# A change to a kernel

A Trainium2 kernel in Tile. Each change is traced through the code before it is run; then its result is given, and at the end why.

## The inputs

From the reference program:

~~~python
D_MODEL = 1024
BATCH = 1
SEQ = 256
DEPTH = 2
DEC_BATCH = 1
DEC_SEQ = 512
PAST_LEN = 128
N_MIXERS = 2
N_A_LAYERS = (DEPTH + 1) // 2
N_B_LAYERS = DEPTH // 2
HEAD_DIM = 64
ROPE_THETA = 10000.0
RMS_EPS = 1e-6
BLOCK = 128
A_HEADS = D_MODEL // HEAD_DIM
A_KV_HEADS = A_HEADS // 4
A_GROUP = A_HEADS // A_KV_HEADS
A_Q_DIM = A_HEADS * HEAD_DIM
A_KV_DIM = A_KV_HEADS * HEAD_DIM
A_IN_DIM = A_Q_DIM + 2 * A_KV_DIM
WINDOW = 128
A_SPAN = BLOCK + 2 * WINDOW
B_HEADS = D_MODEL // (2 * HEAD_DIM)
B_QK_DIM = B_HEADS * 2 * HEAD_DIM
B_V_DIM = B_HEADS * 2 * HEAD_DIM
B_IN_DIM = 2 * B_QK_DIM + B_V_DIM
D_FF = int(math.ceil(8 * D_MODEL / 3 / 256) * 256)
kernel_name = "hybrid_swa_sink_diffattn_encoder"
_drawn_inputs = setup_inputs
def setup_inputs(seed: int = 0) -> dict:
    key = jax.random.key(seed)
    ks = jax.random.split(key, 20)
    f32 = jnp.float32
    def w(k, shape, fan_in):
        return jax.random.normal(k, shape, f32) * (fan_in ** -0.5)
    def gain(k, shape):
        return 1.0 + 0.05 * jax.random.normal(k, shape, f32)
    return {
        "x_prompt": jax.random.normal(ks[0], (BATCH, SEQ, D_MODEL), f32),
        "x_sample": jax.random.normal(ks[1], (DEC_BATCH, DEC_SEQ, D_MODEL), f32),
        "norm_mix_pre": gain(ks[2], (DEPTH, D_MODEL)),
        "norm_mix_post": gain(ks[3], (DEPTH, D_MODEL)),
        "norm_ffn_pre": gain(ks[4], (DEPTH, D_MODEL)),
        "norm_ffn_post": gain(ks[5], (DEPTH, D_MODEL)),
        "a_w_in": w(ks[6], (N_A_LAYERS, D_MODEL, A_IN_DIM), D_MODEL),
        "a_w_o": w(ks[7], (N_A_LAYERS, A_Q_DIM, D_MODEL), A_Q_DIM),
        "a_sinks": jax.random.normal(ks[8], (N_A_LAYERS, A_HEADS), f32),
        "b_w_in": w(ks[9], (N_B_LAYERS, D_MODEL, B_IN_DIM), D_MODEL),
        "b_w_o": w(ks[10], (N_B_LAYERS, B_V_DIM, D_MODEL), B_V_DIM),
        "b_lambda_q1": 0.1 * jax.random.normal(ks[11], (N_B_LAYERS, HEAD_DIM), f32),
        "b_lambda_k1": 0.1 * jax.random.normal(ks[12], (N_B_LAYERS, HEAD_DIM), f32),
        "b_lambda_q2": 0.1 * jax.random.normal(ks[13], (N_B_LAYERS, HEAD_DIM), f32),
        "b_lambda_k2": 0.1 * jax.random.normal(ks[14], (N_B_LAYERS, HEAD_DIM), f32),
        "b_subln": gain(ks[15], (N_B_LAYERS, 2 * HEAD_DIM)),
        "ffn_w_gate_up": w(ks[16], (DEPTH, D_MODEL, 2 * D_FF), D_MODEL),
        "ffn_w_down": w(ks[17], (DEPTH, D_FF, D_MODEL), D_FF),
    }
def setup_inputs(seed=0):
    import zlib
    import numpy as np
    out = dict(_drawn_inputs(seed))
    spreads = {}
    factors = {'a_sinks': 8.0, 'b_lambda_k2': 3.644}
    for name, (base, spread) in spreads.items():
        noise = np.random.default_rng([zlib.crc32(name.encode()), seed]).standard_normal(out[name].shape)
        drawn = base * np.exp(spread * noise) if base else spread * noise
        out[name] = __import__('jax').numpy.asarray(drawn.astype(out[name].dtype))
    for name, factor in factors.items():
        out[name] = (out[name] * factor).astype(out[name].dtype)
    return out
~~~

## The kernel

This version passes the check below. Parts that the changes do not touch are left out, as marked.

~~~python
import math
from contextlib import ExitStack
import concourse.bass as bass
import concourse.tile as tile
from concourse import mybir
from concourse._compat import with_exitstack
from concourse.masks import make_identity
F32 = mybir.dt.float32
F32R = mybir.dt.float32r
BF16 = mybir.dt.bfloat16
AF = mybir.ActivationFunctionType
ALU = mybir.AluOpType
AX = mybir.AxisListType
PSUM = bass.MemoryType.PSUM
P = 128
D = 1024
KT = D // P
HD = 64
DFF = 2816
NCH = DFF // P
NPAIR = NCH // 2
DOWN = ("b11", "t1", "t2", "b22", "t3", "t4")
# ... lines 23 to 29 stand in the diff
HALF = 384
EPS = 1e-6
MASK = -3.0e38
V_HEADS = (2, 3, 3)
LAMBDA_INIT = 0.8 - 0.6 * math.exp(-0.3)
def a_fill():
    out = [("kv", 0, 0), ("kv", 1, 0), ("kv", 2, 0), ("q", 0, 0), ("kv", 3, 0), ("kv", 4, 0), ("kv", 5, 0)]
    out += [("q", 1, 0), ("q", 0, 1), ("q", 1, 1)]
    out += [("q", 2, 0), ("q", 3, 0), ("k", 8, 0), ("q", 2, 1), ("q", 3, 1), ("k", 8, 1)]
    for g in (2, 3):
        out += [("q", f, half) for half in range(2) for f in (2 * g, 2 * g + 1)]
    return out
def a_items():
# ... lines 43 to 45 left out
    out += [(3, t, j) for t in range(2, NT) for j in range(4)]
    marks = ((0, 7.0), (6, 9.7), (24, 13.0), (48, 18.2), (80, 24))
    at = [p + (q - p) * i / (n - m) for (m, p), (n, q) in zip(marks, marks[1:]) for i in range(n - m)]
    return out, at
def b_fill():
    qk = lambda hs, halves, kinds: [(kind, h, i) for i in halves for h in hs for kind in kinds]
    v = lambda g: [("v", g, t) for t in range(NT)]
# ... lines 53 to 92 left out
):
    nc = tc.nc
    const = ctx.enter_context(tc.tile_pool(name="const", bufs=1))
    dram = ctx.enter_context(tc.tile_pool(name="dram", bufs=1, space=bass.MemoryType.DRAM))
    xpool = ctx.enter_context(tc.tile_pool(name="xpool", bufs=2))
    wpool = ctx.enter_context(tc.tile_pool(name="wpool", bufs=6))
    gpool = ctx.enter_context(tc.tile_pool(name="gpool", bufs=1))
    hpool = ctx.enter_context(tc.tile_pool(name="hpool", bufs=1))
    scr = ctx.enter_context(tc.tile_pool(name="scr", bufs=3))
    small = ctx.enter_context(tc.tile_pool(name="small", bufs=8))
    ps = ctx.enter_context(tc.tile_pool(name="ps", bufs=8, space=PSUM))
    def bank(name):
        return ps.tile([P, 512], F32, tag="ps", name=name)
    ident = const.tile([P, P], F32, name="ident")
# ... lines 107 to 110 left out
    early = early_stack.enter_context(tc.tile_pool(name="early", bufs=1, side="right", reuse_waits="tile"))
    mask = early.tile([P, 3 * P], F32, name="mask")
    nc.gpsimd.memset(mask, 0.0)
    for at, step, mult in ((0, 1, -1), (2 * P, -1, 1)):
# ... lines 115 to 152 left out
    raw_src, units = [], []
    def plain(src, n):
# ... lines 155 to 160 left out
    for n2 in range(2):
        for i in range(4):
            plain(wo[0, n2, i], 1024)
    def ffn_units(layer):
        for c in range(AHEAD):
            plain(wgu[layer, c, 0], 1024)
        for c in range(NCH):
            gate = len(raw_src)
            if c >= AHEAD:
                units.append(("gate", gate, 1024))
            raw_src.append((wgu[layer, c, 0], 1024, "w"))
            up = len(raw_src)
            raw_src.append((wgu[layer, c, 1], 1024, "y" if c > 1 else "w"))
            units.extend([("t32", (gate, up), 1024), ("t14", (gate, up), 1024)])
        for kind, quarter, home in (
                ("plain", (1, 0), "w"), ("b11", (0, 0), "tt"), ("t1", (0, 1), "rb"), ("t2", (1, 1), "w"),
                ("b22", (1, 1), "w"), ("t3", (1, 0), "w"), ("t4", None, None)):
            for g in range(NGRP):
                n = 512 * min(2, NPAIR - 2 * g)
                units.append((kind, len(raw_src) if quarter else g, n))
                if quarter:
                    raw_src.append((wd[layer, quarter[0], quarter[1], g, :, :n], n, home))
    ffn_units(0)
    seen = set()
    for kind, n, _ in b_fill():
        if (kind, n) in seen:
            continue
        seen.add((kind, n))
        if kind == "v":
            for i in range(4 if V_HEADS[n] == 3 else 2):
                w = 2 * HALF if V_HEADS[n] == 3 else D
                plain(wbv[n, i, :, :w], w)
        else:
            plain(wb[n, "qk".index(kind)], D)
    for n2 in range(2):
        for i in range(4):
# ... lines 197 to 203 stand in the diff
        with ExitStack() as after:
            if dpool[0] is not None:
                after.enter_context(tc.issue_after(state["load"].ins))
            state["load"] = nc.sync.dma_start(out=dst, in_=src)
    def fetch(upto=None):
        while state["dma"] < (len(raw_src) if upto is None else upto):
            i = state["dma"]
            src, n, home = raw_src[i]
            if upto is None and (state[home] >= RAW[home] or home in quarters and dpool[0] is None):
                break
            if RAW["w"] <= i < 4:
                raw = first.tile([P, 768], F32, name=f"wraw{i}")
            elif home == "y":
                raw = new_y(f"wraw{i}")
            elif home in quarters:
                small_one = n < 1024
                raw = dpool[0].tile(
                    [P, n], F32, tag=home + "s" * small_one, name=f"{home}{i}", bufs=1 if small_one else NPAIR // 2)
            else:
                raw = wpool.tile([P, 1024], F32, tag="wraw", name=f"wraw{i}", bufs=RAW["w"])
            if not RAW["w"] <= i < 4:
                state[home] += 1
            load(raw[:, :n], src)
            raws[i] = raw
            state["dma"] += 1
    def two_parts(hi, lo, src):
        state["raw_hi"] = nc.scalar.copy(out=hi, in_=src)
        state["raw_lo"] = nc.vector.tensor_tensor(out=lo, in0=src, in1=hi.bitcast(F32), op=ALU.subtract)
    def prepare(upto):
        while state["split"] < min(upto, len(units)):
            i = state["split"]
            kind, r, n = units[i]
            if kind != "t4":
                fetch((r[1] if kind in ("t32", "t14") else r) + 1)
            hi = wpool.tile([P, 1024], F32R, tag="whi", name=f"whi{i}", bufs=RING)
            lo = wpool.tile([P, 1024], F32R, tag="wlo", name=f"wlo{i}", bufs=RING)
            if kind in ("plain", "gate"):
                src = raws[r]
            elif kind == "t14":
                src = raws[r[0]]
            elif kind in DOWN:
                raw = raws[r][:, :n] if kind != "t4" else None
                if kind in ("b11", "t1"):
                    home = raw_src[r][2]
                    quarters[home].append(raw)
                    raws.pop(r)
                    state[home] -= 1
                tt = quarters["tt"][0] if kind not in ("b11", "b22") else None
                rb = quarters["rb"][0] if kind in ("b22", "t3") else None
                if kind in ("t1", "t2"):
                    nc.vector.tensor_tensor(out=tt, in0=raw, in1=tt, op=ALU.subtract)
                src = {"b11": raw, "b22": raw, "t3": rb}.get(kind, tt)
            else:
                g, u = (raws[j] for j in r)
                b11, b21, b12, b22 = g[:, :512], g[:, 512:], u[:, :512], u[:, 512:]
                both = xpool.tile([P, 1024], F32R, tag="x", name=f"b22{i}")
                b22s[i] = both[:, :512], both[:, 512:]
                two_parts(*b22s[i], b22)
                nc.vector.tensor_tensor(out=b11, in0=b12, in1=b11, op=ALU.subtract)
                nc.vector.tensor_tensor(out=b12, in0=b12, in1=b22, op=ALU.subtract)
                nc.vector.tensor_tensor(out=b22, in0=b22, in1=b11, op=ALU.subtract)
# ... lines 265 to 270 stand in the diff
                two_parts(hi[:, :n], lo[:, :n], src[:, :n])
            if kind == "b22":
                nc.vector.tensor_tensor(out=rb, in0=rb, in1=raw, op=ALU.subtract)
            elif kind == "t3":
                nc.vector.tensor_tensor(out=tt, in0=raw, in1=tt, op=ALU.subtract)
            if kind in DOWN:
                if kind in ("t1", "t2", "t3", "t4"):
                    quarters["tt"].append(quarters["tt"].pop(0))
                if kind in ("b22", "t3"):
                    quarters["rb"].append(quarters["rb"].pop(0))
                if kind == "t4":
                    quarters["tt"].pop()
                if kind == "t3":
                    quarters["rb"].pop()
            parts[i] = hi, lo
            state["split"] += 1
            if kind in ("plain", "t14", "t2", "b22", "t3"):
                for j in r if kind == "t14" else (r,):
                    raws.pop(j)
                    if not RAW["w"] <= j < 4:
                        state[raw_src[j][2]] -= 1
            fetch()
    def take(n):
        i = state["used"]
        state["used"] += n
# ... lines 296 to 302 stand in the diff
    def product_steps(out, pairs, start=True, stop=True, more=False):
        last = len(pairs) - 1
        def step(i):
# ... lines 306 to 312 stand in the diff
            s()
    def releasing(steps, n, keep=0):
        out = []
        for i, s in enumerate(steps):
            out.append(s)
            if (i + 1) % (len(steps) // n) == 0:
                live = n - 1 - i // (len(steps) // n)
                if live >= keep:
                    out.append(lambda live=live: free(live))
        return out
    def weave(a, b):
        na, nb = len(a), len(b)
        ia = ib = 0
        while ia < na or ib < nb:
# ... lines 327 to 329 left out
            else:
                b[ib]()
                ib += 1
    def placed(a, at, b):
        out = []
        for i in range(len(b) + 1):
            out += [s for s, k in zip(a, at) if k == i] + b[i:i + 1]
        return out
    def rstd(ss, eps, name):
        w = ss.shape[1]
        r = small.tile([P, 8], F32, tag="rstd", name=f"rstd_{name}")
        state["rstd"] = nc.scalar.activation(out=r[:, :w], in_=ss, func=AF.Identity, bias=eps)
        nc.gpsimd.tensor_tensor(out=r[:, :w], in0=r[:, :w], in1=mhalf[:, :w], op=ALU.pow)
# ... lines 343 to 349 stand in the diff
    def new_y(name):
        return scr.tile([P, D], F32, tag="y", name=f"y_{name}")
    def gain(src, tag, name):
        g = gpool.tile([P, D], F32, tag=tag, name=f"{tag}{name}")
        nc.sync.dma_start(out=g, in_=src.partition_broadcast(P))
        return g
    h_hi = [hpool.tile([P, KT, HALF], F32R, name=f"hhi{i}") for i in range(2)]
    h_lo = [hpool.tile([P, KT, HALF], F32R, name=f"hlo{i}") for i in range(2)]
    def htile(t, k):
        half, at = t // 3, (t % 3) * P
        return h_hi[half][:, k, at:at + P], h_lo[half][:, k, at:at + P]
    x_in = [xp[t * P:(t + 1) * P, :] if t < 2 else xs[(t - 2) * P:(t - 1) * P, :] for t in range(NT)]
    x_out = [yp[t * P:(t + 1) * P, :] if t < 2 else ys[(t - 2) * P:(t - 1) * P, :] for t in range(NT)]
    x_at = [x_in]
    for i in range(3):
        x_at.append([dram.tile([P, D], F32, name=f"xd{i}_{t}") for t in range(NT)])
    x_at.append(x_out)
    def load_x(sub, t):
        x = xpool.tile([P, D], F32, tag="x", name=f"x{sub}_{t}")
        nc.sync.dma_start(out=x, in_=x_at[sub][t])
        return x
    def transposes(src, t, name, scale=None):
        half, at = t // 3, (t % 3) * P
        def step(b):
            tp = bank(f"tp_{name}_{b}")
            for j in range(4):
                k = 4 * b + j
                nc.tensor.transpose(tp[:, j * P:(j + 1) * P], src[:, k * P:(k + 1) * P], ident)
            v = tp.rearrange("p (k n) -> p k n", k=4)
            h4 = h_hi[half][:, 4 * b:4 * b + 4, at:at + P]
            l4 = h_lo[half][:, 4 * b:4 * b + 4, at:at + P]
            if scale is None:
                split(h4, l4, v)
            else:
                nc.scalar.activation(out=h4, in_=v, func=AF.Copy, scale=scale)
# ... lines 385 to 397 stand in the diff
        if t < 3:
            for b in range(2):
                tp = turn(b)
                split(*into(0, b), v4(tp))
                nc.scalar.copy(out=o[t][:, b * 512:(b + 1) * 512], in_=tp)
            return
        a11, a12 = o[t - 3][:, :512], o[t - 3][:, 512:]
        s1, a22, s3, s2 = o[t][:, :512], o[t][:, 512:], src[:, :512], src[:, 512:]
        tp1, tp0 = turn(1), turn(0)
        nc.scalar.copy(out=a22, in_=tp1)
        split(*into(1, 1), v4(tp1))
        nc.vector.tensor_tensor(out=s1, in0=tp0, in1=a22, op=ALU.add)
        nc.vector.tensor_tensor(out=s3, in0=tp0, in1=a11, op=ALU.subtract)
        nc.vector.tensor_tensor(out=s2, in0=s1, in1=a11, op=ALU.subtract)
# ... lines 412 to 419 stand in the diff
        def stage_a():
            with tc.high_priority():
                r[0] = rstd(ss[:, 1:2], ss[:, 0:1], f"post{sub}_{t}")
        def stage_b():
            with tc.high_priority():
                state["add"] = nc.vector.scalar_tensor_tensor(
                    out=x, in0=m, scalar=r[0], in1=x, op0=ALU.mult, op1=ALU.add)
                if g is not None:
                    r[1] = row_rstd(x, y, f"pre{sub + 1}_{t}")
            nc.sync.dma_start(out=x_at[sub + 1][t], in_=x)
        def stage_c():
            with tc.high_priority():
# ... lines 432 to 438 stand in the diff
        return [stage_a, stage_b] + ([stage_c, stage_d] if g is not None else [])
    def last_tile(sub, t, m, ssy, x, r):
        halves = [slice(0, 512), slice(512, 1024)]
        for c, q in zip(halves, (nc.sync, nc.scalar)):
            nc.vector.scalar_tensor_tensor(
                out=x[:, c], in0=m[:, c], scalar=r, in1=x[:, c], op0=ALU.mult, op1=ALU.add)
            q.dma_start(out=x_at[sub + 1][t][:, c], in_=x[:, c])
    def staged(sub, units, o, sq, g, comb=None):
# ... lines 447 to 459 stand in the diff
                break
            st.append(finish(sub, t, o, sq[t], x, g, comb))
            st[i][0]()
        if g is None:
            return []
        return [st[NT - 2][2], st[NT - 1][1], st[NT - 2][3], st[NT - 1][2], st[NT - 1][3]]
    def rope(t1, t2, dst, src, n, t):
        pos = t - seq_of(t)[0]
        h = HD // 2
        nc.vector.tensor_tensor(
            out=t1[:, :n], in0=src, in1=cos_sb[:, pos:pos + 1, :].broadcast_to([P, n, HD]), op=ALU.mult)
        nc.vector.tensor_tensor(
            out=t2[:, :n, :h], in0=src[:, :, h:], in1=sin_sb[:, pos:pos + 1, :h].broadcast_to([P, n, h]), op=ALU.mult)
        nc.vector.tensor_tensor(
            out=t2[:, :n, h:], in0=src[:, :, :h], in1=sin_sb[:, pos:pos + 1, h:].broadcast_to([P, n, h]), op=ALU.mult)
        nc.vector.tensor_tensor(out=dst, in0=t1[:, :n], in1=t2[:, :n], op=ALU.add)
    def column_blocks(taken, width):
        return [tuple(w[:, j * width:(j + 1) * width] for w in s) for s in taken for j in range(2)]
    def out_unit(t, wk, o, n2, gp, sq, name):
        pm = bank(name)
# ... lines 480 to 486 stand in the diff
            else:
                ss, y = sq[t][0], new_y(name)
                junk = y[:, :512]
                sq[t] = ss, y
            nc.scalar.activation(out=junk, in_=pm, func=AF.Square, scale=D ** -0.5, accum_out=ss[:, n2:n2 + 1])
            nc.vector.tensor_tensor(
                out=o[t][:, n2 * 512:(n2 + 1) * 512], in0=pm, in1=gp[:, n2 * 512:(n2 + 1) * 512], op=ALU.mult)
            if n2 == 0:
                sq[t] = ss, None
                nc.scalar.activation(out=ss[:, 0:1], in_=ss[:, 0:1], func=AF.Identity, bias=eps_sb[:, 0:1])
    UP, DOWNROWS = slice(0, HD), slice(HD, P)
    def rotate(ap, tab, pm, half, name, scale, place, z_bufs=2):
        x = xpool.tile([P, 2, HALF], F32, tag="x", name=f"x{name}")
        s, r = x[:, 0], x[:, 1]
        nc.scalar.activation(out=s, in_=pm, func=AF.Copy, scale=scale)
        for a in range(4):
            nc.gpsimd.dma_start(out=r[a * 32:a * 32 + 32], in_=s[(a ^ 1) * 32:(a ^ 1) * 32 + 32])
        z = ap.tile([P, HALF], F32, tag="z", name=f"z{name}", bufs=z_bufs)
        state["mark"] = nc.vector.tensor_tensor(out=z, in0=s, in1=tab[0][:, half], op=ALU.mult)
        def rest():
            nc.vector.tensor_tensor(out=r, in0=r, in1=tab[1][:, half], op=ALU.mult)
            nc.vector.tensor_tensor(out=z, in0=z, in1=r, op=ALU.add)
            place(z)
        return rest
    def place_q(d, z):
        for c, (rows, other) in enumerate(((UP, DOWNROWS), (DOWNROWS, UP))):
            nc.scalar.copy(out=d[rows, c], in_=z[rows])
        for c, (rows, other) in enumerate(((UP, DOWNROWS), (DOWNROWS, UP))):
            nc.vector.tensor_tensor(out=d[other, c], in0=z[rows], in1=d[rows, c].bitcast(F32), op=ALU.subtract)
    def place_k(homes, z):
        sides = ((UP, DOWNROWS), (DOWNROWS, UP))
        for (rows, other), v in zip(sides, homes):
            nc.scalar.copy(out=v[rows, 0], in_=z[rows])
        for (rows, other), v in zip(sides, homes):
            nc.vector.tensor_tensor(out=v[rows, 1], in0=z[rows], in1=v[rows, 0].bitcast(F32), op=ALU.subtract)
# ... lines 522 to 526 left out
    def mixer_a(gains, first_steps, o):
        with ExitStack() as st:
            ap = st.enter_context(tc.tile_pool(name="apool", bufs=1, side="right", reuse_waits="tile"))
# ... lines 530 to 548 left out
            def straight(i, t):
                wide = column_blocks(held("kv", 4), HALF)
                pm = bank(f"pkva{t}")[:, :HALF]
                steps = product_steps(pm, [(htile(t, k), wide[k]) for k in range(KT)])
                if t == NT - 1:
                    steps = [s for j, s in enumerate(steps) for s in [s] + [drop] * (j % 2)]
                def end():
                    vv[t] = ap.tile([P, 4, HD], F32, tag="v", name=f"va{t}", bufs=NT)
                    nc.scalar.copy(out=vv[t], in_=pm[:, :256].rearrange("p (n d) -> p n d", d=HD))
                    sp = ap.tile([P, 2, 2, 2, HD], F32R, tag=f"eT{t % 2}", name=f"sp{t}")
                    own = ap.tile([P, 3, 2, HD], F32, tag="eT2", name=f"kr{t}")
                    kr, t1, t2 = (own[:, i] for i in range(3))
                    rope(t1, t2, kr, pm[:, 256:].rearrange("p (n d) -> p n d", d=HD), 2, t)
                    if t == 0:
                        kk[0], kk[1] = new_k(0), new_k(1)
                    for j in range(2):
                        both = kr[:, j:j + 1].broadcast_to([P, 2, HD])
                        nc.scalar.copy(out=sp[:, j, 0], in_=both)
                        nc.vector.tensor_tensor(out=sp[:, j, 1], in0=both, in1=sp[:, j, 0].bitcast(F32), op=ALU.subtract)
                    def turn():
                        tk = ps.tile([P, 512], F32R, tag="ps", name=f"tka{t}")
                        for j in range(2):
                            for part in range(2):
                                c = 2 * j + part
                                nc.tensor.transpose(
                                    tk[:, c * P:(c + 1) * P], sp[:, j, part].rearrange("p a d -> p (a d)"), ident_r)
                        for j in range(2):
                            nc.scalar.copy(
                                out=kk[j][:, :, t * P:(t + 1) * P],
                                in_=tk.bitcast(F32)[:, 2 * j * P:2 * (j + 1) * P].rearrange("p (a n) -> p a n", a=2))
                    pending[i + 2] = turn
                return steps + [end]
            def rotated(kind, f, half):
# ... lines 582 to 584 left out
                pm = bank(f"pqa{f}_{half}")[:, :HALF]
                steps = product_steps(pm, [
# ... lines 587 to 598 left out
                return steps + [lambda: waiting.append(rotate(ap, tab, pm, half, f"{kind}a{f}_{half}", 1.0, place, 1))]
# ... lines 600 to 636 left out
            def turn_e(g, t, j):
# ... lines 638 to 644 left out
                tp = bank(f"tpe{g}_{t}_{j}")
# ... lines 646 to 666 left out
            def split_o(t, k0, k1):
                half, at = t // 3, (t % 3) * P
                split(h_hi[half][:, k0:k1, at:at + P], h_lo[half][:, k0:k1, at:at + P],
                      o[t][:, k0 * P:k1 * P].rearrange("p (k n) -> p k n", n=P))
            items, at = a_items()
# ... lines 672 to 683 left out
            units = a_fill()
# ... lines 685 to 703 left out
            gp = gains[0]()
            wk_o, sq = column_blocks(take(4), 512), {}
# ... lines 706 to 720 left out
    def project(o, layer, sub, turn_o, gp, g_next, wk, sq, done):
        gs = ExitStack()
        gpool2 = gs.enter_context(tc.tile_pool(name=f"comb{layer}", bufs=1, side="right", reuse_waits="tile"))
        comb = {
            n: tuple(gpool2.tile([P, 4, HALF], F32R, name=f"{n}{part}_{layer}") for part in ("hi", "lo"))
# ... lines 726 to 733 left out
        units = {}
        for t in range(NT):
            steps = []
# ... lines 737 to 744 left out
    def mixer_b(gains, first_steps, o):
        with ExitStack() as st:
            ap = st.enter_context(tc.tile_pool(name="bpool", bufs=1, side="right", reuse_waits="tile"))
# ... lines 748 to 764 left out
            def rotated(kind, h, half):
                (whi, wlo), = held((kind, h), 1)
                bk = bank(f"p{kind}b{h}_{half}")
                pm = bk[:, :HALF]
                steps = product_steps(pm, [
# ... lines 770 to 782 left out
                scale = HD ** -0.5 if kind == "q" else 1.0
                return steps + [
                    lambda: waiting.append(rotate(ap, tab, pm, half, f"{kind}b{h}_{half}", scale, place))]
            def straight(g, t):
# ... lines 787 to 789 left out
                pm = bank(f"pvb{g}_{t}")[:, :n]
                steps = product_steps(pm, [(htile(t, k), wide[k]) for k in range(KT)])
                if t == NT - 1:
                    per = KT // len(taken)
                    steps = [s for i, s in enumerate(steps) for s in [s] + [lambda: drop(1)] * ((i + 1) % per == 0)]
                def end():
                    vv[g, t] = ap.tile([P, n], F32, tag="v", name=f"vb{g}_{t}", bufs=8)
                    nc.scalar.copy(out=vv[g, t], in_=pm)
                return steps + [end]
            blocks = {}
            def score(i):
# ... lines 801 to 803 left out
                at = slice(t % 3 * P, (t % 3 + 1) * P)
# ... lines 805 to 808 left out
                ss = [bank(f"bsc{i}_{c}")[:, :n * P] for c in range(2)]
# ... lines 810 to 829 left out
            def turn_heads(t, k0, k1):
                half, at = t // 3, (t % 3) * P
                n = k1 - k0
                def step():
                    tp = bank(f"tp_o1_{t}_{k0}")
# ... lines 835 to 843 left out
            def turn_e(i):
                first, n = seq_of(i % NT)
                a, _ = blocks[i]
                tp = bank(f"tpa{i}")
# ... lines 848 to 852 left out
            def values(i):
# ... lines 854 to 865 left out
                sq = ap.tile([P, P], F32, tag="sq", name=f"sq{i}")
                nc.scalar.activation(out=sq, in_=oh, func=AF.Square, accum_out=ssh[t][:, h:h + 1])
                if h in (3, 6, 7):
# ... lines 869 to 871 left out
                    rb = r.rearrange("p (h o) -> p h o", o=1).broadcast_to([P, hs.stop - hs.start, P])
# ... lines 873 to 890 left out
            for i, (kind, n, j) in enumerate(b_fill()):
                fill = straight(n, j) if kind == "v" else rotated(kind, n, j)
                fill = first_steps.pop(i, []) + fill
                now = [(at, f, m) for at, f, m in events if i <= at < i + 1]
# ... lines 895 to 897 left out
                for s in placed(att, [int((at - i) * len(fill)) for at, _, _ in now], fill):
# ... lines 899 to 901 left out
            gp, g_next = gains()
            wk_o = column_blocks(take(4), 512)
            sq = {}
            out = [out_unit(t, wk_o, o, 0, gp, sq, f"po1_0_{t}") for t in range(3)]
            S = lambda h, t: do(score, h * NT + t)
            T = lambda h, t: do(turn_e, h * NT + t)
            V = lambda h, t: do(values, h * NT + t)
# ... lines 909 to 914 left out
            run += S(7, 4) + T(7, 2) + V(7, 1) + out[2][2:4] + O(0, 2) + O(5, 0)
            run += S(7, 5) + T(7, 3) + V(7, 2) + out[0][7:] + O(1, 2) + O(3, 1)
            run += T(7, 4) + V(7, 3) + out[2][4:7] + out[1][7:] + O(2, 2) + O(4, 1) + T(7, 5) + V(7, 4)
            run += O(5, 1) + out[2][7:] + V(7, 5) + O(3, 2)
            for s in run:
                s()
        return project(o, 1, 2, lambda t: turn_o[t][2:], gp, g_next, wk_o, sq, 3)
    def ffn(layer, later, comb, cpool, cstack, ostack, gains):
        sub = 2 * layer + 1
        at_hand = [
            dram.tile([P, 7, min(2, NPAIR - 2 * g), HALF], F32, name=f"act{layer}_{g}") for g in range(NGRP)]
        a_ops = {
# ... lines 927 to 933 stand in the diff
            ah, al = a_ops[a]
            products(banks[c], [
                (tuple(v[:, part * 512 + k * P:part * 512 + (k + 1) * P] for v in unit), (ah[:, k], al[:, k]))
                for k in range(4)], not more, True, more)
        def temp(tag, c, bufs, pool=None, shape=(P, HALF)):
# ... lines 939 to 975 stand in the diff
        def p3(c):
            mul(W, c, "pw", "s4", b22s.pop(u1_at[c]), 0, True)
            first_half(c)
        def first_half(c):
# ... lines 980 to 987 stand in the diff
            nc.vector.tensor_tensor(out=s1, in0=s3, in1=a22, op=ALU.add)
            nc.vector.tensor_tensor(out=s2, in0=s1, in1=a11, op=ALU.subtract)
            nc.vector.tensor_tensor(out=s3, in0=s3, in1=a11, op=ALU.subtract)
# ... lines 991 to 997 stand in the diff
            mul(Y, c, "py", "a11", unit, 0)
# ... lines 999 to 1005 stand in the diff
            mul(Y, c, "py", "s2", unit, 1, True)
            u2[c] = kept("ku", c, Y[c])
        def q5(c, unit):
            mul(W, c, "pw", "s1", unit, 0)
            sv[c] = kept("kw", c, W[c])
        def q7(c, unit):
            mul(Y, c, "py", "s3", unit, 0, True)
            u3 = kept("kv", c, Y[c])
            if c % 2 == 0:
                out[c // 2] = temp("st", c, 2, shape=(P, 7, HALF))
            nc.vector.tensor_tensor(out=out[c // 2][:, 5 + c % 2], in0=u3, in1=sv.pop(c), op=ALU.add)
        def q4(c, unit):
            mul(Y, c, "py", "a22", unit, 1, True)
            u = temp("u3", c, 1)
            nc.scalar.activation(out=u, in_=Y.pop(c), func=AF.Silu)
            gated(c, u)
# ... lines 1022 to 1062 stand in the diff
                acts.prepare(2)
            u1 = take_u1(c)
            q6(c, u1)
            u2_, = take(1)
            q5(c, u2_), q7(c, u1), free(1)
            p3(c)
            q4(c, u2_), free(0)
        steps.close()
        cstack.close()
        with ExitStack() as st:
            dp = st.enter_context(tc.tile_pool(name=f"down{layer}", bufs=1, reuse_waits="tile"))
            acts.pool = dpool[0] = dp
            y = [dp.tile([P, D], F32, name=f"yf{layer}_{t}") for t in range(NT)]
            final = g_next is None
            sq, fin, x_of, V, W, V2 = {}, {}, {}, {}, {}, []
            left, right = slice(0, 512), slice(512, 1024)
            def run(p, gs, wk, tiles, into, first=None, last=None, w=512, part=0, more=True):
                gs = list(gs)
                todo = [(g, j) for g in gs for j in range(min(2, NPAIR - 2 * g))]
                for n, (g, j) in enumerate(todo):
                    a = acts.of(p, g)
                    b = tuple(v[:, j * 512 + part:j * 512 + part + w] for v in wk[g])
                    for i in tiles:
                        products(
                            into[i][:, :w], [(tuple(v[:, j, i * P:(i + 1) * P] for v in a), b)],
                            first and n == 0, bool(last) and n == len(todo) - 1, more and p > 2)
            def half_end(t, c, src, second):
                other = left if c is right else right
                if not second:
                    sq[t] = small.tile([P, 2], F32, tag="sso", name=f"ss_{layer}_{t}"), None
                    junk = y[t][:, other]
                else:
                    sq[t] = sq[t][0], new_y(f"pd{layer}_{t}")
                    junk = sq[t][1][:, :512]
                ss, n = sq[t][0], int(second)
# ... lines 1098 to 1109 left out
            def add(t, c, b):
# ... lines 1111 to 1126 left out
            X = banks("px2_")
            whole(0, X, {})
            V = banks("pv")
            whole(1, V, {0: [do(keep, i, left, X[i]) for i in range(3)]})
            X = None
            W = banks("pw2_")
# ... lines 1133 to 1212 left out
            junk = new_y("last")
            ss = sq[5][0]
# ... lines 1215 to 1226 left out
            last_tile(sub, 5, y[5], sq[5], x_of[5], rstd(ss4[:, 1:2], ss[:, 0:1], "last"))
    class Acts:
# ... lines 1229 to 1233 left out
        def prepare(self, upto, forced=True):
            total = 7 * NGRP
            while self.n < min(upto, total):
                q = self.n
                if not forced and 2 <= q < total - TAIL and self.user.get(self.slot(q), -1) >= self.done:
                    break
                p, g = divmod(q, NGRP)
                n = min(2, NPAIR - 2 * g)
                shape = [P, n, HALF]
                name = f"{self.layer}_{q}"
                if q < 2:
                    raw = xpool.tile(shape, F32, tag="x", name=f"araw{name}")
                else:
                    raw = self.pool.tile(shape, F32, tag="araw", name=f"araw{name}", bufs=2)
                load(raw, self.at[g][:, p])
                if q < 2:
                    hi = scr.tile(shape, F32R, tag="y", name=f"ahi{name}")
                    lo = (xpool if q else scr).tile(shape, F32R, tag="x" if q else "y", name=f"alo{name}")
                elif q < total - TAIL:
                    s = self.slot(q)
                    self.user[s] = q
                    half, at = divmod(s, 4)
                    hi, lo = (h[half][:, 2 * at:2 * at + n] for h in (h_hi, h_lo))
                else:
                    hi, lo = (
                        self.pool.tile(
                            shape, F32R, tag="rbs" if (n, part) == (1, "hi") else "rb", name=f"a{part}{name}",
                            bufs=1 if (n, part) == (1, "hi") else NPAIR // 2)
                        for part in ("hi", "lo"))
                split(hi, lo, raw)
                self.got[q] = hi, lo
                self.n += 1
# ... lines 1266 to 1268 left out
        def used(self, n):
# ... lines 1270 to 1310 left out
    def rows(name):
        stack = ExitStack()
        pool = stack.enter_context(tc.tile_pool(name=name, bufs=1, reuse_waits="tile"))
# ... lines 1314 to 1317 left out
    o, ostack = rows("oa")
    later, *held = mixer_a((lambda: gain(g_post[0], "gpost", "0"), lambda: gain(g_pre[1], "gpre", "1")), ready, o)
    later = ffn(0, later, *held, ostack, lambda: gains(1))
    o, ostack = rows("ob")
# ... lines 1322 to 1324 left out
def _layout(inp):
# ... lines 1326 to 1342 left out
    at = 0
# ... lines 1344 to 1381 left out
        nc.dram_tensor(n, s, F32, kind="ExternalOutput").ap() for n, s in (("yp", (256, D)), ("ys", (512, D)))
# ... lines 1383 to 1388 left out
~~~

## The check

Each version is built for the chip and then run in the instruction-level simulator with its race detector on. The run must end, and the outputs must be finite and agree with the reference within bounds. A version can fail by a data race, a semaphore race, a deadlock, NaN or inf, wrong values, a read of memory that it has not written, or a refusal by the build. The simulator fills memory that was never written with NaN and refuses most reads of bytes that still belong to an earlier tile. Tile gives a tile its slot at its first write; tiles of one tag take their slots in the order in which the code first writes them, while other ready work may be reordered; a deadlock over slots is found when the kernel is built.

## Change 1, to the kernel above

~~~diff
--- before.py
+++ after.py
@@ -23,7 +23,7 @@
 RING = 5
 NGRP = (NPAIR + 1) // 2
 RAW = {"w": 2, "y": 2, "tt": 2, "rb": 2}
-AHEAD = 4
+AHEAD = 6
 TAIL = 3
 SEQS = ((0, 2), (2, 4))
 NT = 6
@@ -197,7 +197,7 @@
             plain(wo[1, n2, i], 1024)
     ffn_units(1)
     raws, parts, b22s = {}, {}, {}
-    state = {"dma": 0, "split": 0, "used": 0, "w": 0, "y": 0, "tt": 0, "rb": 0}
+    state = {"dma": 0, "split": 0, "used": 0, "w": 0, "y": 0, "tt": 0, "rb": 0, "behind": None, "after": None, "hold": False}
     tpool, dpool = [None], [None]
     quarters = {"tt": [], "rb": []}
     def load(dst, src):
@@ -265,6 +265,8 @@
                 nc.vector.tensor_tensor(out=b21, in0=b21, in1=b22, op=ALU.subtract)
                 src = u
             with ExitStack() as after:
+                if state["after"] is not None:
+                    after.enter_context(tc.issue_after(state["after"].ins))
                 if 4 <= i < 8:
                     after.enter_context(tc.issue_after(state["rstd"].ins))
                     after.enter_context(tc.issue_after(state["scaled"].ins))
@@ -296,7 +298,8 @@
         prepare(i + n)
         return [parts.pop(j) for j in range(i, i + n)]
     def free(n_live):
-        prepare(state["used"] - n_live + RING)
+        if not state["hold"]:
+            prepare(state["used"] - n_live + RING)
     def split(hi, lo, src):
         state["hi"] = nc.scalar.copy(out=hi, in_=src)
         state["lo"] = nc.vector.tensor_tensor(out=lo, in0=src, in1=hi.bitcast(F32), op=ALU.subtract)
@@ -306,7 +309,7 @@
             (ah, al), (bh, bl) = pairs[i]
             nc.tensor.matmul(out, ah, bh, start=start and i == 0, stop=False, skip_group_check=more)
             nc.tensor.matmul(out, ah, bl, start=False, stop=False, skip_group_check=more)
-            nc.tensor.matmul(out, al, bh, start=False, stop=stop and i == last, skip_group_check=more)
+            state["mm"] = nc.tensor.matmul(out, al, bh, start=False, stop=stop and i == last, skip_group_check=more)
         return [lambda i=i: step(i) for i in range(len(pairs))]
     def products(out, pairs, start=True, stop=True, more=False):
         for s in product_steps(out, pairs, start, stop, more):
@@ -343,7 +346,8 @@
         return r[:, :w]
     def row_rstd(src, junk, name):
         ss = small.tile([P, 1], F32, tag="ss", name=f"ss_{name}")
-        nc.scalar.activation(out=junk, in_=src, func=AF.Square, scale=D ** -0.5, accum_out=ss)
+        with tc.issue_after(state["behind"].ins) if state["behind"] else ExitStack():
+            nc.scalar.activation(out=junk, in_=src, func=AF.Square, scale=D ** -0.5, accum_out=ss)
         return rstd(ss, eps_sb[:, 0:1], name)
     def scaled(y, src, r, g):
         state["scaled"] = nc.vector.scalar_tensor_tensor(out=y, in0=src, scalar=r, in1=g, op0=ALU.mult, op1=ALU.mult)
@@ -385,13 +389,15 @@
                 nc.vector.scalar_tensor_tensor(
                     out=l4, in0=v, scalar=scale, in1=h4.bitcast(F32), op0=ALU.mult, op1=ALU.subtract)
         return [lambda: step(0), lambda: step(1)]
+    last_sums = []
     def combine(src, t, name, comb, o):
         at = (t % 3) * P
         def turn(b):
             tp = bank(f"tp_{name}_{b}")
-            for j in range(4):
-                k = 4 * b + j
-                nc.tensor.transpose(tp[:, j * P:(j + 1) * P], src[:, k * P:(k + 1) * P], ident)
+            with tc.issue_after(state["mm"].ins):
+                for j in range(4):
+                    k = 4 * b + j
+                    nc.tensor.transpose(tp[:, j * P:(j + 1) * P], src[:, k * P:(k + 1) * P], ident)
             return tp
         v4 = lambda v: v.rearrange("p (k n) -> p k n", k=4)
         into = lambda half, b: tuple(v[half][:, 4 * b:4 * b + 4, at:at + P] for v in (h_hi, h_lo))
@@ -412,8 +418,13 @@
         split(*(v[:, :, at:at + P] for v in comb["s2"]), v4(s2))
         split(*into(1, 0), v4(s3))
         split(*(v[:, :, at:at + P] for v in comb["s1"]), v4(s1))
-        nc.vector.tensor_tensor(out=a12, in0=a12, in1=s2, op=ALU.subtract)
-        split(*(v[:, :, at:at + P] for v in comb["s4"]), v4(a12))
+        def fourth():
+            nc.vector.tensor_tensor(out=a12, in0=a12, in1=s2, op=ALU.subtract)
+            split(*(v[:, :, at:at + P] for v in comb["s4"]), v4(a12))
+        if t == 3:
+            fourth()
+        else:
+            last_sums.append(fourth)
     def finish(sub, t, o, ssy, x, g, comb):
         r = {}
         m, (ss, y) = o[t], ssy
@@ -432,7 +443,8 @@
                 scaled(y, x, r[1], g)
         def stage_d():
             if comb is not None:
-                combine(y, t, f"h{sub + 1}_{t}", comb, o)
+                with tc.high_priority() if t in (1, 2, NT - 1) else ExitStack():
+                    combine(y, t, f"h{sub + 1}_{t}", comb, o)
                 return
             for s in transposes(y, t, f"h{sub + 1}_{t}"):
                 s()
@@ -447,13 +459,22 @@
         st = []
         for i, t in enumerate((0, 3, 1, 2, 4, 5) if comb is not None else range(NT)):
             x = load_x(sub, t)
+            state["hold"] = i == NT - 1 and g is not None
             units[t][0]()
+            state["hold"] = False
             if i >= 2 and g is not None:
                 st[i - 2][2]()
+                if i == NT - 1:
+                    st[i - 2][3]()
+                    state["behind"] = state["hi"]
             if i >= 1:
                 st[i - 1][1]()
+            state["behind"] = None
+            if i == NT - 1 and g is not None:
+                state["after"] = state["lo"]
             units[t][1]()
-            if i >= 2 and g is not None:
+            state["after"] = None
+            if 2 <= i < NT - 1 and g is not None:
                 st[i - 2][3]()
             if g is None and t == NT - 1:
                 last_tile(sub, t, o[t], sq[t], x, sq["last"])
@@ -480,7 +501,10 @@
         steps = product_steps(pm, [(htile(t, k), wk[k]) for k in range(KT)])
         if t == NT - 1:
             steps = releasing(steps, 4)
-        return steps + [lambda: project_end(t, pm, o, n2, gp, sq, name)]
+        def end():
+            with tc.high_priority() if t == NT - 1 and n2 else ExitStack():
+                project_end(t, pm, o, n2, gp, sq, name)
+        return steps + [end]
     def project_end(t, pm, o, n2, gp, sq, name):
             if n2 == 0:
                 ss, junk = small.tile([P, 2], F32, tag="sso", name=f"ss_{name}"), o[t][:, 512:]
@@ -927,7 +951,7 @@
             "a11": (h_hi[0][:, 0:4], h_lo[0][:, 0:4]), "a12": (h_hi[0][:, 4:8], h_lo[0][:, 4:8]),
             "a22": (h_hi[1][:, 4:8], h_lo[1][:, 4:8]), "s3": (h_hi[1][:, 0:4], h_lo[1][:, 0:4]), **comb}
         steps = ExitStack()
-        X, Y, Z, W, sv, ga, u2, u3, out = ({} for _ in range(9))
+        X, Y, W, sv, ga, u2, out = ({} for _ in range(7))
         def mul(banks, c, name, a, unit, part, more=False):
             if not more:
                 banks[c] = bank(f"{name}{layer}_{c}")[:, :HALF]
@@ -939,37 +963,38 @@
             return (pool or tpool[0]).tile(list(shape), F32, tag=tag, name=f"{tag}{layer}_{c}", bufs=bufs)
         def p1(c, unit):
             mul(X, c, "px", "a11", unit, 0)
-            sv[c] = temp("sv", c, AHEAD + 1, cpool)
-            nc.scalar.copy(out=sv[c], in_=X[c])
+            sv[c] = temp("sv", c, AHEAD, cpool)
+            with tc.high_priority():
+                nc.scalar.copy(out=sv[c], in_=X[c])
         def p2(c, unit):
             mul(X, c, "px", "a12", unit, 1, True)
-            ga[c] = temp("ga", c, AHEAD + 1, cpool)
-            nc.scalar.activation(out=ga[c], in_=X.pop(c), func=AF.Silu)
+            ga[c] = temp("ga", c, AHEAD, cpool)
+            with tc.high_priority():
+                nc.scalar.activation(out=ga[c], in_=X.pop(c), func=AF.Silu)
         def p6(c, unit):
-            mul(Y, c, "py", "s2", unit, 1)
+            Y[c] = bank(f"py{layer}_{c}")[:, :HALF]
+            nc.scalar.copy(out=Y[c], in_=sv.pop(c))
+            mul(Y, c, "py", "s2", unit, 1, True)
             u2[c] = temp("u2", c, 1)
             nc.scalar.copy(out=u2[c], in_=Y[c])
-            nc.vector.tensor_tensor(out=u2[c], in0=u2[c], in1=sv[c], op=ALU.add)
-        def p7(c, unit):
-            mul(Y, c, "py", "s3", unit, 0, True)
-            u3[c] = temp("u3", c, 1)
-            nc.scalar.copy(out=u3[c], in_=Y.pop(c))
-            nc.vector.tensor_tensor(out=u3[c], in0=u3[c], in1=sv.pop(c), op=ALU.add)
         def p5(c, unit):
             mul(W, c, "pw", "s1", unit, 0)
             if c % 2 == 0:
                 out[c // 2] = temp("st", c, 2, shape=(P, 7, HALF))
             nc.scalar.copy(out=out[c // 2][:, 5 + c % 2], in_=W[c])
-        def c22(c):
+        def p7(c, unit):
+            mul(Y, c, "py", "s3", unit, 0, True)
+            u3 = temp("u3", c, 1)
+            nc.scalar.copy(out=u3, in_=Y[c])
             v = out[c // 2][:, 5 + c % 2]
-            nc.vector.tensor_tensor(out=v, in0=v, in1=u3[c], op=ALU.add)
+            nc.vector.tensor_tensor(out=v, in0=v, in1=u3, op=ALU.add)
         def p4(c, unit):
-            mul(Z, c, "pz", "a22", unit, 1)
-        def c21(c):
-            u = u3.pop(c)
-            nc.vector.tensor_tensor(out=u, in0=u, in1=Z.pop(c), op=ALU.add)
-            nc.scalar.activation(out=u, in_=u, func=AF.Silu)
+            mul(Y, c, "py", "a22", unit, 1, True)
+            u = temp("u4", c, 1)
+            nc.scalar.activation(out=u, in_=Y.pop(c), func=AF.Silu)
             gated(c, u)
+            if c % 2:
+                operands(c)
         def gated(c, u):
             v = out[c // 2][:, 5 + c % 2]
             nc.vector.tensor_tensor(out=v, in0=v, in1=u, op=ALU.mult)
@@ -980,8 +1005,6 @@
             u, v = u2.pop(c), out[c // 2]
             nc.vector.tensor_tensor(out=u, in0=W.pop(c), in1=u, op=ALU.add)
             nc.vector.tensor_tensor(out=v[:, 1 - c % 2], in0=u, in1=ga.pop(c), op=ALU.mult)
-            if c % 2 and c < AHEAD:
-                operands(c)
         def operands(c):
             v = out[c // 2]
             a12, a11, s1, s2, s4, s3, a22 = (v[:, i] for i in range(7))
@@ -991,7 +1014,7 @@
             nc.vector.tensor_tensor(out=s4, in0=a12, in1=s2, op=ALU.subtract)
             nc.gpsimd.dma_start(out=at_hand[c // 4][:, :, c // 2 % 2], in_=out.pop(c // 2))
         def kept(name, c, b):
-            v = cpool.tile([P, HALF], F32, tag="sv", name=f"{name}{layer}_{c}", bufs=AHEAD + 1)
+            v = cpool.tile([P, HALF], F32, tag="sv", name=f"{name}{layer}_{c}", bufs=AHEAD)
             nc.scalar.copy(out=v, in_=b)
             return v
         def q1(c, unit):
@@ -999,7 +1022,7 @@
             sv[c] = kept("sv", c, Y[c])
         def q2(c, unit):
             mul(X, c, "px", "a12", unit, 1)
-            v = ga[c] = temp("ga", c, AHEAD + 1, cpool)
+            v = ga[c] = temp("ga", c, AHEAD, cpool)
             nc.vector.tensor_tensor(out=v, in0=X.pop(c), in1=sv.pop(c), op=ALU.add)
             nc.scalar.activation(out=v, in_=v, func=AF.Silu)
         def q6(c, unit):
@@ -1022,41 +1045,46 @@
             if c % 2:
                 operands(c)
         c4, b5, d4, c5, d5 = later
-        c4(), b5()
+        with tc.issue_after(state["lo"].ins):
+            c4()
+        b5()
         u = take(2)
         p1(0, u[0]), p1(1, u[1])
+        c5()
+        p2(0, u[0]), free(1)
         d4()
-        p2(0, u[0]), free(1), p2(1, u[1]), free(0)
-        c5()
+        p2(1, u[1]), free(0)
         u = take(2)
-        p1(2, u[0]), p1(3, u[1])
+        p1(2, u[0])
         d5()
+        p1(3, u[1])
         p2(2, u[0]), free(1)
-        ostack.close()
-        tpool.append(steps.enter_context(tc.tile_pool(name=f"steps{layer}", bufs=1, reuse_waits="tile")))
-        tpool.pop(0)
         p2(3, u[1]), free(0)
+        u = take(2)
+        p1(4, u[0]), p1(5, u[1])
+        p2(4, u[0]), free(1), p2(5, u[1]), free(0)
         u1_at = {}
         def take_u1(c):
             u1_at[c] = state["used"]
             return take(1)[0]
-        u1, (u2_,) = take_u1(0), take(1)
-        p4(0, u2_)
         for c in range(AHEAD):
-            p6(c, u1), p5(c, u2_), p7(c, u1), c22(c), c21(c), free(0)
-            if c + 1 < AHEAD:
-                u1, (u2_,) = take_u1(c + 1), take(1)
-                p4(c + 1, u2_)
-            else:
-                u0, = take(1)
-                q1(c + 1, u0)
+            u1 = take_u1(c)
+            u2_, = take(1)
+            if c == 0:
+                with tc.issue_after(state["raw_lo"].ins):
+                    while last_sums:
+                        last_sums.pop(0)()
+                ostack.close()
+                tpool.append(steps.enter_context(tc.tile_pool(name=f"steps{layer}", bufs=1, reuse_waits="tile")))
+                tpool.pop(0)
+            p6(c, u1), p5(c, u2_), p7(c, u1), free(1)
             p3(c)
+            p4(c, u2_), free(0)
         for c in range(AHEAD, NCH):
             if c == NCH - 2:
                 gp, g_next = gains()
-            if c > AHEAD:
-                u0, = take(1)
-                q1(c, u0)
+            u0, = take(1)
+            q1(c, u0)
             q2(c, u0), free(0)
             if c == NCH - 1:
                 acts = Acts(at_hand, layer)
~~~

### Trace

1. Hunks in order.
 - `AHEAD` 4→6: six gate chunks come first; tags "sv" and "ga" get 6 buffers (were 5).
 - `state` gains `behind`, `after`, `hold`.
 - `prepare` can put `two_parts` behind `state["after"]`; `free` is skipped under `hold`.
 - `product_steps` records `state["mm"]`.
 - `row_rstd` puts its Square behind `state["behind"]`.
 - `combine`: transposes go behind `mm`; for t = 4, 5 the `s4` sum moves into `last_sums`.
 - `stage_d`, `staged`, `out_unit`: priorities, order, hold.
 - `ffn`: Z bank, `c22`, `c21` gone; `p6` seeds a PSUM bank by `nc.scalar.copy`; `p4` accumulates in Y; tag "u4" is new; `kept` and `ga` have 6 buffers.
 - Driver: new order of c5, d4, d5; two more gates; `last_sums` is popped at c = 0 behind `state["raw_lo"]`.

2. Buffers "sv"/"ga". `p1(0)`..`p1(5)` first-write six "sv" tiles, and `p2` six "ga" tiles, before any is popped: 6 of 6. `p6(0)` pops `sv[0]`; `p3(0)` pops `ga[0]` through the second-half code. The next "sv" is `q1(6)`, after all six `p6`. `q2(6)` writes a seventh "ga" after `p3(0)`. In the late loop, q1, q6 and q5 each take one "sv" tile per trip, well below 6. This closes. Growth is 2 × 1536 B, plus 1536 B for "u4"; the total cannot be formed from what is printed.

3. Names. `state["mm"]` is set by every product step, and products precede the first `combine`. `state["hi"]` and `state["lo"]` are set by the splits of earlier combines before `behind` and `after` read them. At i = 5, `st[3][3]()` runs combine for t = 2, whose `split` sets both. `raw_lo` is set by every prepared unit. No name is read unset.

4. Does skipping `free` under `hold` lose a preparation? `prepare(upto)` is cumulative, and `take` itself calls `prepare(i + n)`. A skipped call only delays. This closes.

5. Deferred sums: do the bytes stay? `fourth` reads `a12 = o[t-3][:, 512:]` and `s2 = src[:, 512:]`, a "y" tile. `ostack.close()` stands after the pop, so `o` lives. The "y" tiles of t = 4, 5 stay live until the pop; `scr` has 3. A weight raw of home "y" for chunk 2 can take the slot of t = 2's tile. The lifetimes are ordered, but when the deferred work may issue has to be followed.

6. Which instruction is `raw_lo` at the pop? Let U be the index of gate unit 0. Units U..U+5 are the six gates ("plain"). Then U+6 = t32 of chunk 0, U+7 = t14 of 0, U+8 = t32 of 1, U+9 = t14 of 1, U+10 = t32 of 2.
 After `p2(4)`, `free(1)` gives `prepare(U+6-1+5)` = U+10 units. After `p2(5)`, `free(0)` gives `prepare(U+11)`, which prepares U+10. At c = 0, `take_u1(0)` calls `prepare(U+7)` and `take(1)` calls `prepare(U+8)`; neither adds anything. So `raw_lo` is the final vector subtract of unit U+10.

7. What does that subtract need? For t32 the code writes `both = xpool.tile([P, 1024], F32R, tag="x", ...)` and `two_parts(*b22s[i], b22)`. Then `nc.vector.tensor_tensor(out=b22, in0=b22, in1=b11, ...)` overwrites `b22` in place. That write must follow the reads by the first `two_parts`. Then `src = u`, and `two_parts(hi[:, :n], lo[:, :n], src[:, :n])` reads the result. So `raw_lo` of U+10 comes after the first write of U+10's "x" tile.

8. Is there a slot for it? `xpool` has `bufs=2`, and tag "x" carries no override here. The last "x" tiles in order are b22 of U+6, b22 of U+8, b22 of U+10. The third needs the slot of the first, U+6. Its last reader is `p3(0)`: `mul(W, c, "pw", "s4", b22s.pop(u1_at[c]), 0, True)`, with `u1_at[0]` = U+6. So U+10's "x" tile waits for the matmuls of `p3(0)`.

9. What does `p3(0)` need? Its other operand is `a_ops["s4"]`, which comes from `comb`. `mul` reads `ah[:, k]`, all 384 columns. Columns 128..255 and 256..383 (t = 4, 5) are written only by `split(*(v[:, :, at:at + P] for v in comb["s4"]), v4(a12))` in `fourth`. So `p3(0)` waits for both deferred sums.

10. What do the sums wait for? They run under `with tc.issue_after(state["raw_lo"].ins):`, which adds an edge to `raw_lo` from every instruction traced on that instruction's engine. `raw_lo` is `nc.vector.tensor_tensor`. The subtract into `a12` and the low part of the split are vector instructions, so both are held. The scalar copy for the high part reads the new `a12`, so it follows too.
 The ring is: `fourth` after `raw_lo` of U+10; that after U+10's "x" tile; that after release of U+6's "x" tile; that after `p3(0)`; that after `comb["s4"]`; that after `fourth`.

11. Can any edge fall away? Could U+10 be unprepared at the pop? `free(0)` is outside `hold`, `prepare` is forced, and its own `fetch` call brings the raws whatever the RAW limits. Could reordering give U+10 the slot of U+8 instead? That one is released by `p3(1)`, later still and also reading "s4". Could the edge be only a hint? It is an ordering edge on the vector queue, so the held subtract cannot be issued first. Before the change `s4` was written in `combine` with no such edge, so `p3(0)` could run and free the slot; t32 of chunk 2 merely waited.

12. Remaining: the PSUM seed in `p6`. The bank is written by ScalarE, then matmuls run with start False. The Trainium skill's PSUM page says that ScalarE writes neither set nor clear the written bits, and that a matmul without the first flag overwrites where the bit is clear. Slots in write order: px0, px1, two "tp" banks of t = 4, px2, two of t = 5, px3, then px4, px5, py0. With eight slots taken in turn, py0 gets a bank last used by four fp32 transposes. If each transpose carries the first flag, only columns 384..511 keep a set bit, and the seed in 0..383 is lost. That depends on slot choice and on the transposes' flags, which are not printed. It would give wrong values, but only in a kernel that gets to run.

13. Other `issue_after` uses that the change adds: `c4` behind `lo`, transposes behind `mm`, Square behind `hi`, `two_parts` behind `state["after"]`. Each names earlier work; no return path through a slot was found in the printed lines.

14. Weighing. The ring of step 10 does not depend on timing: two "x" slots, three b22 tiles, and an order edge that puts the producer of "s4" behind the third of them. It is met when the schedule is built, before any value is computed. The seed loss of step 12 is possible and comes second. The forecast is a deadlock over the "x" slots, found at build.

Verdict before the run: it deadlocks (chance of passing: 5 in 100).

### Result

The version deadlocked.

~~~text
DeadlockException: Deadlock detected!
Tile y_wraw34_3695 (needed by I-3696, InstDMACopy from kernel.py::207) is waiting for a slot of tag 'y' of pool 'scr' (bufs=3); all of that tag's slots are held by y_po0_1_4_3327, y_po0_1_5_3424, y_wraw32_3691.
Tile rope0_7714 (needed by I-7715, InstDMACopy from kernel.py::776) is waiting for a slot of tag 'gpost' of pool 'gpool' (bufs=1); all of that tag's slots are held by gpost1_6115.
Tile rope1_7716 (needed by I-7717, InstDMACopy from kernel.py::776) is waiting for a slot of tag 'gpre' of pool 'gpool' (bufs=1); all of that tag's slots are held by gpre2_6117.
Tile b2231_3713 (needed by I-3714, InstTensorCopy from kernel.py::230) is waiting for a slot of tag 'x' of pool 'xpool' (bufs=2); all of that tag's slots are held by b2227_3533, b2229_3632.
Tile wraw35_3782 (needed by I-3783, InstDMACopy from kernel.py::207) is waiting for a slot of tag 'wraw' of pool 'wpool' (bufs=2); all of that tag's slots are held by wraw31_3689, wraw33_3693.
If the tiles on a line above must be live at the same time, raise bufs= for their tag or give some of them another tag.
  line 1412, in kernel: with tile.TileContext(nc) as tc:
~~~

## Why change 1 failed

Another version passed the same check. Against the failing version:

~~~diff
--- before.py
+++ after.py
@@ -271,6 +271,8 @@
                     after.enter_context(tc.issue_after(state["rstd"].ins))
                     after.enter_context(tc.issue_after(state["scaled"].ins))
                 two_parts(hi[:, :n], lo[:, :n], src[:, :n])
+            if kind == "t14" and units[i - 2][0] == "plain":
+                state["t14_lo"] = state["raw_lo"]
             if kind == "b22":
                 nc.vector.tensor_tensor(out=rb, in0=rb, in1=raw, op=ALU.subtract)
             elif kind == "t3":
@@ -973,6 +975,7 @@
                 nc.scalar.activation(out=ga[c], in_=X.pop(c), func=AF.Silu)
         def p6(c, unit):
             Y[c] = bank(f"py{layer}_{c}")[:, :HALF]
+            nc.tensor.matmul(Y[c], h_hi[0][:, 0, :P], h_hi[0][:, 0], start=True, stop=True)
             nc.scalar.copy(out=Y[c], in_=sv.pop(c))
             mul(Y, c, "py", "s2", unit, 1, True)
             u2[c] = temp("u2", c, 1)
@@ -1062,7 +1065,11 @@
         p2(3, u[1]), free(0)
         u = take(2)
         p1(4, u[0]), p1(5, u[1])
-        p2(4, u[0]), free(1), p2(5, u[1]), free(0)
+        p2(4, u[0]), free(1)
+        with tc.issue_after(state["t14_lo"].ins):
+            while last_sums:
+                last_sums.pop(0)()
+        p2(5, u[1]), free(0)
         u1_at = {}
         def take_u1(c):
             u1_at[c] = state["used"]
@@ -1072,8 +1079,8 @@
             u2_, = take(1)
             if c == 0:
                 with tc.issue_after(state["raw_lo"].ins):
-                    while last_sums:
-                        last_sums.pop(0)()
+                    for f in last_sums:
+                        f()
                 ostack.close()
                 tpool.append(steps.enter_context(tc.tile_pool(name=f"steps{layer}", bufs=1, reuse_waits="tile")))
                 tpool.pop(0)
~~~

The deferred sums close a ring through tag "x". `fourth`, which writes the t = 4 and t = 5 columns of `comb["s4"]`, is traced under `with tc.issue_after(state["raw_lo"].ins):`. The preceding `free(0)` prepares up to U+11 units, so with U = 21 the last prepared unit is 31, the t32 of chunk 2, and `raw_lo` is its final vector subtract.

That subtract follows the first write of `b2231`. `xpool` has `bufs=2`, and the message shows both slots held by `b2227` and `b2229`. `b2227` is freed only by `p3(0)`, which multiplies it with "s4"; `b2229` goes later, in `p3(1)`. `p3(0)` needs the sums, and the sums wait for unit 31.

The lines for `y_wraw34` and `wraw35` are likely consequences: the sums still read `y_po0_1_4` and `y_po0_1_5`, and `wraw31` serves unit 31. The `rope` waits come later.

The deciding rule is in the code and the Tile semantics: an `issue_after` edge plus two slots. Before the change `combine` wrote "s4" without that edge.

The repair cures it: `t14_lo` belongs to unit 28, which needs no new "x" slot, and the sums are traced after `free(1)`, before unit 31 is prepared. The later `for f in last_sums` finds an empty list.

On a chip. The build stops while the instructions are being ordered, so no program exists and nothing reaches a chip.

The trace in hindsight. The forecast was right, by the right cause; steps 6 to 10 decided it, and `b2227`, `b2229`, `b2231` match U+6, U+8, U+10.

Step 2 is false: "q1, q6 and q5 each take one "sv" tile per trip". `q7` also calls `kept("kv", c, Y[c])`, so four calls use that tag per trip; the conclusion of no shortage there stands. The same step says that `p3(0)` pops `ga[0]` "through the second-half code"; the printed `p3` calls `first_half`, which holds `ga.pop(c)`, and the order of the pops is unaffected.

Step 12 rested on slot choice and on transpose flags. Its seed loss was not run in the failing version. The passing version does not have it: `nc.tensor.matmul(Y[c], h_hi[0][:, 0, :P], h_hi[0][:, 0], start=True, stop=True)` sets the written bits of all 384 columns before `nc.scalar.copy`.

The result settles step 11: the edge is binding.

To carry over. When work is deferred behind "the latest" instruction, count which unit that names at that point, and check whether its tile slot is freed only by a consumer of the deferred work.
